# A change to a kernel

A Trainium2 kernel in Tile. Each change is traced through the code before it is run; then its result is given, and at the end why.

## The inputs

From the reference program:

~~~python
D_MODEL = 1024
BATCH = 1
SEQ = 512
DEPTH = 2
DEC_BATCH = 1
DEC_SEQ = 32
PAST_LEN = 256
CHUNK = 64
N_LEFT_CHUNKS = 8
N_BAND = N_LEFT_CHUNKS + 1
BAND_ROWS = N_LEFT_CHUNKS * CHUNK
HEAD_DIM = 64
N_HEADS_A = 8
W_A = N_HEADS_A * HEAD_DIM
REL_CLIP = 128
N_HEADS_B = 8
W_B = N_HEADS_B * HEAD_DIM
W_C = 512
N_BLOCKS_C = 8
BLOCK_C = W_C // N_BLOCKS_C
CONV_W = 4
LRU_C = 8.0
PLE_DIM = 256
N_BRANCH = 3
ROPE_BASE = 10000.0
ALPHA = (2 * DEPTH) ** 0.25
BETA = (8 * DEPTH) ** -0.25
LN_EPS = 1e-5
NEG_INF = -1e30
SPLITS = [W_A] * 4 + [W_B] * 4 + [W_C] * 2 + [D_MODEL] * 3
N_IN = sum(SPLITS)
kernel_name = 'hybrid_chunk_stream_encoder_step'
_drawn_inputs = setup_inputs
def setup_inputs(seed: int = 0) -> dict:
    key = jax.random.key(seed)
    ks = iter(jax.random.split(key, 32))
    def nrm(shape, scale):
        return jax.random.normal(next(ks), shape, jnp.float32) * scale
    rows = min(BAND_ROWS, PAST_LEN)
    a0 = jax.random.uniform(next(ks), (DEPTH, W_C), jnp.float32, 0.9, 0.999)
    sig = a0 ** (1.0 / LRU_C)
    return {
        'x_prompt': nrm((BATCH, SEQ, D_MODEL), 1.0),
        'x_sample': nrm((DEC_BATCH, DEC_SEQ, D_MODEL), 1.0),
        'p_prompt': nrm((DEPTH, BATCH, SEQ, PLE_DIM), 1.0),
        'p_sample': nrm((DEPTH, DEC_BATCH, DEC_SEQ, PLE_DIM), 1.0),
        'cache_k_a': nrm((DEPTH, DEC_BATCH, rows, N_HEADS_A, HEAD_DIM), 1.0),
        'cache_v_a': nrm((DEPTH, DEC_BATCH, rows, N_HEADS_A, HEAD_DIM), 1.0),
        'state_ret': nrm((DEPTH, DEC_BATCH, N_HEADS_B, HEAD_DIM, HEAD_DIM), 0.5),
        'state_conv': nrm((DEPTH, DEC_BATCH, CONV_W - 1, W_C), 1.0),
        'state_lru': nrm((DEPTH, DEC_BATCH, W_C), 0.5),
        'w_in': nrm((DEPTH, D_MODEL, N_IN), D_MODEL ** -0.5),
        'rel_table': nrm((DEPTH, N_HEADS_A, 2 * REL_CLIP + 1), 0.5),
        'gn_gain': 1.0 + nrm((DEPTH, W_B), 0.1),
        'conv_w': nrm((DEPTH, CONV_W, W_C), CONV_W ** -0.5),
        'conv_b': nrm((DEPTH, W_C), 0.02),
        'w_gate_a': nrm((DEPTH, N_BLOCKS_C, BLOCK_C, BLOCK_C), BLOCK_C ** -0.5),
        'b_gate_a': nrm((DEPTH, W_C), 0.02),
        'w_gate_x': nrm((DEPTH, N_BLOCKS_C, BLOCK_C, BLOCK_C), BLOCK_C ** -0.5),
        'b_gate_x': nrm((DEPTH, W_C), 0.02),
        'lru_lambda': jnp.log(sig) - jnp.log1p(-sig),
        'w_branch': nrm((DEPTH, N_BRANCH, W_A, D_MODEL), (W_A ** -0.5) * BETA),
        'w_out': nrm((DEPTH, D_MODEL, D_MODEL), (D_MODEL ** -0.5) * BETA),
        'ln_gain': 1.0 + nrm((DEPTH, D_MODEL), 0.05),
        'ln_bias': nrm((DEPTH, D_MODEL), 0.02),
        'w_ple': nrm((DEPTH, PLE_DIM, D_MODEL), PLE_DIM ** -0.5),
        'w_ple_gate': nrm((DEPTH, D_MODEL, D_MODEL), D_MODEL ** -0.5),
    }
def setup_inputs(seed=0):
    import zlib
    import numpy as np
    out = dict(_drawn_inputs(seed))
    spreads = {}
    factors = {'cache_k_a': 8.0,
     'cache_v_a': 7.447,
     'rel_table': 8.0,
     'gn_gain': 7.822,
     'b_gate_a': 8.0,
     'b_gate_x': 7.785}
    for name, (base, spread) in spreads.items():
        noise = np.random.default_rng([zlib.crc32(name.encode()), seed]).standard_normal(out[name].shape)
        drawn = base * np.exp(spread * noise) if base else spread * noise
        out[name] = jnp.asarray(drawn.astype(out[name].dtype))
    for name, factor in factors.items():
        out[name] = (out[name] * factor).astype(out[name].dtype)
    return out
~~~

## The kernel

This version passes the check below. Parts that the changes do not touch are left out, as marked.

~~~python
from contextlib import ExitStack
import numpy as np
import concourse.bass as bass
import concourse.tile as tile
from concourse import mybir
from concourse._compat import with_exitstack
F32 = mybir.dt.float32
F32R = mybir.dt.float32r
AF = mybir.ActivationFunctionType
ALU = mybir.AluOpType
MUL, ADD, SUB = ALU.mult, ALU.add, ALU.subtract
L = 2
D = 1024
NP, NS = 512, 32
N = NP + NS
H2 = N // 2
SPANS = ((0, 288), (288, N))
MM0 = 512 - SPANS[0][1]
TILES = ((0, 128), (128, 256), (256, 288), (288, 416), (416, N))
TILES_OF = ((0, 1, 2), (3, 4))
PAST = 256
HB = 64
ALPHA = float((2 * L) ** 0.25)
EPS = 1e-5
NEG = -1e30
BRANCH = {"A": 0, "B": 1, "C": 2}
COL0 = {"qa": 0, "ka": 512, "va": 1024, "za": 1536, "qb": 2048, "kb": 2560, "vb": 3072, "zb": 3584,
        "xr": 4096, "zc": 4608, "gA": 5120, "gB": 6144, "gC": 7168}
def layer_units():
    u = [[("pl", f)] for f in range(8)]
    u += [[("xr", 0), ("xr", 1)], [("wg", 0)], [("xr", 2)], [("xr", 3)]]
    u += [[("va", t)] for t in range(4)]
    for t in range(4):
# ... lines 34 to 39 left out
    u += [[(k, f)] for k in ("wo", "pg") for f in range(8)]
    return u
def blocks_of(kind):
    return 2 if kind == "pl" else 4 if kind[0] == "b" else 8
UNITS = layer_units()
BLOCKS = [(kind, t, k) for g in UNITS for k in range(blocks_of(g[0][0])) for kind, t in g]
NB = len(BLOCKS)
NCH = NB // 8
AT = {k: BLOCKS.index((k, 0, 0)) for k in ("xr", "wg", "pg")}
LEAD = 8
HELD = (6, 2)
WARM = 16
PACE = {
    "turn": 2, "tk": 1, "bc0": 3, "bc1": 4, "x": 5,
    "va0": 5, "va": 3, "step": 8, "attn_end": 9, "at1": 3, "at2": 2, "at3": 3, "sample": 11, "sa1": 4, "sa2": 4,
    "sa3": 3, "lt0": 2, "lt00": 8, "lt1": 8, "lt2": 5, "lt3": 3, "lru0": 3, "lru1": 3, "lru2": 1, "lru3": 3,
    "rope1": 6, "rope2": 5, "rope3": 3, "tok": 2, "kv": 4, "mu": 2, "mu2": 2, "dec": 2, "rs": 2, "y1": 3,
    "y2": 1, "y3": 1, "gn": 8, "gn1": 2, "gn2": 6, "gn3": 2}
VEC = {"va": 0, "tok": 0, "p0": 0, "p1": 0, "pt": 0, "kv": 0, "pv": 1, "yb": 0}
C_ID, C_O64, C_O1K, C_MK = 0, 128, 256, 384
C_COS, C_SIN = 512, 512 + N
C_XQ = C_SIN + N
C_XK = C_XQ + 4 * 128
C_G128, C_G32 = C_XK + 4 * 128, C_XK + 4 * 128 + 4
NC_ = C_G32 + 4
P_CW, P_CB, P_BA, P_BX, P_LAM, P_GN, P_LG, P_LB = 0, 16, 20, 24, 28, 32, 36, 44
P_SC, P_SL = 52, 64
P_S0 = 68
NPAR = P_S0 + 256
def constants():
    c = np.zeros((128, NC_), np.float32)
    c[:, C_ID:C_ID + 128] = np.eye(128)
    c[:64, C_O64:C_O64 + 64] = 1 / 64
    c[64:, C_O64 + 64:C_O64 + 128] = 1 / 64
    c[:, C_O1K:C_O1K + 128] = 1 / 1024
    inv = (np.float32(10000.0) ** (-np.arange(32, dtype=np.float32) / np.float32(32))).astype(np.float32)
    pos = np.concatenate([np.arange(NP), PAST + np.arange(NS)]).astype(np.float32)
    ang = (pos[None, :] * inv[:, None]).astype(np.float32).astype(np.float64)
    c[:, C_COS:C_COS + N] = np.tile(np.cos(ang), (4, 1))
    c[:, C_SIN:C_SIN + N] = np.concatenate([-np.sin(ang), np.sin(ang)] * 2)
    lg = np.log1p(-np.exp2(-5.0 - np.arange(8))).astype(np.float32).astype(np.float64)
    i = np.arange(128)
    c[:, C_MK:C_MK + 128] = i[None, :] >= i[:, None]
    for h in range(8):
        rows = slice(64 * (h % 2), 64 * (h % 2) + 64)
        p = h // 2
        c[rows, C_XQ + p * 128:C_XQ + (p + 1) * 128] = np.exp(lg[h] * (i + 1.0))[None]
        c[rows, C_XK + p * 128:C_XK + (p + 1) * 128] = np.exp(-lg[h] * (i + 1.0))[None]
        c[rows, C_G128 + p] = np.exp(lg[h] * 128.0)
        c[rows, C_G32 + p] = np.exp(lg[h] * 32.0)
    return c
def bc(ap, dims):
    return bass.AP(ap.tensor, ap.offset, [ap.ap[0], *dims])
@with_exitstack
def encoder(ctx: ExitStack, tc, xT, pT, W, RB, KC, VC, PAR, CST, LGB, o_y, o_k, o_v, o_rp, o_rs, o_cv, o_lr):
    nc = tc.nc
    V, S, G, T, Q = nc.vector, nc.scalar, nc.gpsimd, nc.tensor, nc.sync
    pool = lambda name, bufs, **k: ctx.enter_context(tc.tile_pool(name=name, bufs=bufs, **k))
    cp = pool("cp", 1)
    slab = pool("slab", 15)
    wr = pool("wr", 4)
    wp = pool("wp", LEAD // 2 + 3)
    tp_ = pool("tmp", 13)
    sm = pool("sm", 6)
    qs = pool("qs", 1)
    PS = bass.MemoryType.PSUM
    ps_mm = pool("ps_mm", 2, space=PS)
    ps_sc = pool("ps_sc", 2, space=PS)
    ps_tp = pool("ps_tp", 1, space=PS)
    ps_pv = pool("ps_pv", 1, space=PS)
    def sl(name, dt=F32, shape=(128, 4, N)):
        return slab.tile(list(shape), dt, tag="slab", name=name)
    def tmp(name, shape=(128, N)):
        return tp_.tile(list(shape), F32, tag="tmp", name=name)
    def psum(kind):
        if kind == "mm":
            return ps_mm.tile([128, 1024], F32, tag="mm", name="mm")
        return {"sc": ps_sc, "tp": ps_tp, "pv": ps_pv}[kind].tile([128, 512], F32, tag=kind, name=kind)
    cst = cp.tile([128, NC_], F32, name="cst")
    par = [cp.tile([128, NPAR], F32, name=f"par{l}") for l in range(L)]
    eps = cp.tile([128, 1], F32, name="eps")
    sp = cp.tile([128, 2, L, 4], F32, name="sp")
    zero = cp.tile([128, H2], F32R, name="zero")
    mhalf = cp.tile([128, 3], F32, name="mhalf")
    bst = cp.tile([128, L, 5, 3, 6], F32, name="bst")
    lnst = cp.tile([128, L, 2, 15], F32, name="lnst")
    warm = cp.tile([128, 1], F32, name="warm")
    o64 = cp.tile([128, 128], F32R, name="o64")
    ident = cst[:, C_ID:C_ID + 128]
    jobs = []
    clock = [0]
    def add(job, delay=1):
        jobs.append([job, clock[0] + delay])
    def tick():
        clock[0] += 1
        stream()
        for j in list(jobs):
            while j[1] <= clock[0]:
                d = next(j[0], None)
                if d is None:
                    jobs.remove(j)
                    break
                j[1] = clock[0] + d
    def need(env, key):
        while key not in env:
            assert jobs, key
            tick()
    raw, parts, held = {}, {}, {}
    at = {"load": 0, "split": 0, "use": 0, "more": 0}
    def load(pieces=1, between=lambda: None):
        c = at["load"]
        while c in held:
            c += 1
        if c < L * NCH:
            t = wr.tile([128, 8, 128], F32, tag="raw", name="raw")
            raw[c] = t
            for k in range(0, 8, 8 // pieces):
                Q.dma_start(out=t[:, k:k + 8 // pieces, :], in_=W[c // NCH, c % NCH, :, k:k + 8 // pieces, :])
                if k == 0:
                    between()
            at["load"] = c + 1
    def split(n, h, lo):
        t = raw[n // 8][:, n % 8:n % 8 + 2]
        S.copy(h, t)
        V.tensor_tensor(lo, t, h.bitcast(F32), SUB)
        parts[n // 2] = (h, lo)
    def hold(n):
        held[n // 8] = sl("held", F32R, (128, 2, 8, 128))
        return [[held[n // 8][:, i, k:k + 2] for i in range(2)] for k in range(0, 8, 2)]
    def stream(lead=LEAD):
        while at["split"] < L * NB and at["split"] <= at["use"] + at["more"] + lead:
            n = at["split"]
            kind, f, k = BLOCKS[n % NB]
            if n // 2 not in parts:
                if kind == "wg" or kind == "pg" and f >= HELD[n // NB]:
                    if n % 8 == 0:
                        at["hold"] = hold(n)
                    h, lo = at["hold"][n % 8 // 2]
                else:
                    h = wp.tile([128, 2, 128], F32R, tag="wh", name="wh")
                    lo = wp.tile([128, 2, 128], F32R, tag="wl", name="wl")
                split(n, h, lo)
                if n % 8 == 6:
                    load()
            at["split"] += 2
    def split_ahead(l):
        for c in range((l + 1) * NCH, (l + 1) * NCH + (AT["xr"] + 16) // 8):
            t = wr.tile([128, 8, 128], F32, tag="raw", name="raw")
            raw[c] = t
            Q.dma_start(out=t, in_=W[c // NCH, c % NCH])
            views = hold(8 * c)
            yield 8
            for i, v in enumerate(views):
                split(8 * c + 2 * i, *v)
                yield 3
    def block(ps, xh, xl, first, last, hfs=(0, 1), n=None):
        if n is None:
            n = at["use"]
            at["use"] += 1
        h, lo = parts[n // 2]
        for i, (w, x) in enumerate(((h, xh), (h, xl), (lo, xh))):
            for hf in hfs:
                a, b = SPANS[hf]
                T.matmul(ps[:, MM0 + a:MM0 + b], lhsT=w[:, n % 2, :], rhs=x[:, a:b],
                         start=first and i == 0, stop=last and i == 2)
    def copy(what, c=0):
        v = VEC[what]
        return V.tensor_copy if v == 1 or v == 2 and c % 2 else S.copy
    def hilo(h, lo, src):
        S.copy(h, src)
        V.tensor_tensor(lo, src, h.bitcast(F32), SUB)
    def busy(n):
        ps = psum("mm")
        for _ in range(n):
            T.matmul(ps[:, :H2], lhsT=zero[:, :128], rhs=zero, start=True, stop=True)
    st = {"xh": [sl("xh", F32R) for _ in range(2)], "xl": [sl("xl", F32R) for _ in range(2)]}
    x0 = [sl("x0") for _ in range(2)]
    ple_in = {}
    def ple_load(l):
        pr = sl("pr")
        ple_in[l] = (pr, sl("phl", F32R))
        for k in range(2):
            Q.dma_start(out=pr[:, k], in_=pT[l, :, k])
    def ple_split(l):
        pr, p2 = ple_in[l]
        for k in range(2):
            hilo(p2[:, k], p2[:, 2 + k], pr[:, k])
    V.memset(zero.bitcast(F32), 0.0)
    busy(WARM)
    V.memset(eps, EPS)
    V.memset(mhalf, -0.5)
    V.memset(lnst, 0.0)
    S.copy(warm, eps)
    load(2, lambda: ple_load(0))
    for k in range(0, 8, 2):
        if k < 6:
            load()
        Q.dma_start(out=x0[k // 4][:, k % 4:k % 4 + 2], in_=xT[:, k:k + 2])
    for l in range(L):
        Q.dma_start(out=par[l], in_=PAR[l])
    def decay_rates():
        t = tmp("rates", (128, 5, L, 4))
        lam, ng, e, z, acc = (t[:, i] for i in range(5))
        for l in range(L):
            V.tensor_copy(lam[:, l], par[l][:, P_LAM:P_LAM + 4])
        stt = V.scalar_tensor_tensor
        steps = [(V.tensor_scalar, ng, lam, -1.0, None, MUL), (V.tensor_tensor, z, lam, ng, ALU.max),
                 (S.activation, e, z, AF.Exp, 0.0, -1.0), (V.tensor_scalar, z, e, 2.0, None, ADD),
                 (V.reciprocal, z, z), (V.tensor_tensor, e, e, z, MUL), (V.tensor_tensor, z, e, e, MUL),
                 (V.tensor_scalar, acc, z, 1.0 / 17, None, MUL)]
        steps += [(stt, acc, acc, 1.0 / q, z, ADD, MUL) for q in (15, 13, 11, 9, 7, 5, 3)]
        steps += [(V.tensor_scalar, acc, acc, 1.0, 2.0, ADD, MUL), (V.tensor_tensor, acc, acc, e, MUL),
                  (stt, acc, ng, 0.0, acc, ALU.max, ADD), (V.tensor_scalar, sp[:, 0], acc, 4.0, None, MUL),
                  (V.tensor_scalar, sp[:, 1], acc, -8.0, None, MUL)]
        for f, *args in steps:
            yield 1
            f(*args)
    def layer(l, env, nxt):
        pa = par[l]
        def pcol(c, t):
            return pa[:, c + t:c + t + 1]
        def flip(dst, src, c0, rows, eng):
            tp = psum("tp")
            for t in range(4):
                T.transpose(tp[:rows, t * 128:(t + 1) * 128], src[:, t, c0:c0 + rows], ident)
            eng(dst, tp[:rows])
        def tok_steps(src, tok, toks, d):
            for c in range(5):
                flip(tok[:, c] if c < 4 else toks, src, c * 128, 128 if c < 4 else NS, copy("va" if src is env["VA"] else "tok", c))
                yield d
        def bias_loads(p):
            for j in range(2):
                b = tmp("bias", (128, 512))
                Q.dma_start(out=b, in_=RB[l, 2 * p + j])
                env["bias", p, j] = b
        def va_job():
            tok, toks = sl("vatok", shape=(128, 4, 512)), tmp("vatoks", (NS, 512))
            yield from tok_steps(env["VA"], tok, toks, PACE["va"])
            env["vatok"], env["vatoks"] = tok, toks
        def exps(x, sc, b):
            s = sm.tile([128, 4], F32, tag="sst", name="sst")
            V.tensor_tensor_reduce(out=x, in0=sc, in1=b, scale=-1.0, scalar=3e38, op0=ADD, op1=ALU.min,
                                   accum_out=s[:, 0:1])
            S.activation(x, x, AF.Exp, bias=s[:, 0:1], scale=-1.0, accum_out=s[:, 1:2])
            return x, s
        def norm(x, s):
            V.reciprocal(s[:, 2:3], s[:, 1:2])
            V.tensor_scalar(x, x, s[:, 2:3], None, MUL)
        def attn_job():
            while not all(k in env for k in ("vatok", "gates", ("K", 0))):
                yield 2
            env["ya"] = sl("ya")
# ... lines 292 to 294 left out
            for p in range(4):
                while ("K", p) not in env:
                    yield 2
                for j in range(2):
                    G.memset(env["bias", p, j][0:64, 448:512], NEG)
                for qs in ((0, 1), (2,), (3,)):
                    if qs[0] == 2 and p < 3:
                        bias_loads(p + 1)
                    add(attn_step(p, qs))
                    yield PACE["step"]
            yield PACE["attn_end"]
            flush()
            env["ya1"] = True
        def flush():
            while env["pvs"]:
                env["pvs"].pop(0)()
        def attn_step(p, qs):
# ... lines 312 to 316 left out
            for j in range(2):
                xs.append(tmp("sx", (128, 512)))
            for i in qs:
                n = (i + 1) * 128
# ... lines 321 to 336 left out
            for j in range(2):
                tp = psum("tp")
                for c in range(0, o, 128):
                    T.transpose(tp[:, c:c + 128], xs[j][:, c:c + 128], ident)
                copy("p%d" % j)(xs[j][:, :o], tp[:, :o])
                yield PACE["at3"]
            env["pvs"].append(lambda: attn_pv(p, qs, xs))
        def attn_pv(p, qs, xs):
# ... lines 345 to 356 left out
            if qs[-1] == 3:
                copy("pv")(env["ya"][:, p, :NP], pv)
        def sample_loads():
            t = sl("kvc", shape=(128, 4 * N))
            ks = t[:, :4 * (PAST + NS)].rearrange("p (a b) -> p a b", a=4)
            vc = t[:, 4 * (PAST + NS):].rearrange("p (a b) -> p a b", a=2)
            Q.dma_start(out=ks[:, :, :PAST], in_=KC[l])
            Q.dma_start(out=vc, in_=VC[l])
            V.tensor_copy(ks[:, :, PAST:], env["kn"])
            return ks, vc
        def sample_job():
            ks, vc = sample_loads()
            sb = [tmp("sb", (128, PAST + NS)) for _ in range(2)]
            for h in range(8):
                Q.dma_start(out=sb[h % 2][32 * (h // 2):32 * (h // 2) + 32],
                            in_=RB[l, h, 0:NS, 128:128 + PAST + NS])
            while "ya" not in env:
                yield 2
            yield PACE["sample"]
            xs = []
            for j in range(2):
                r = slice(64 * j, 64 * j + 64)
                sc = psum("sc")
                for p in range(4):
                    T.matmul(sc[32 * p:32 * p + 32, :PAST + NS], lhsT=env["qs"][r, p], rhs=ks[r, p],
                             tile_position=(64 * j, 32 * p))
                xs.append(exps(tmp("sx", (128, PAST + NS)), sc[:, :PAST + NS], sb[j]))
                yield PACE["sa1"]
            for x in xs:
                norm(*x)
            yield PACE["sa2"]
            pts = []
            for j in range(2):
                x = xs[j][0]
                tp = psum("tp")
                for kt in range(3):
                    rows = 128 if kt < 2 else NS
                    T.transpose(tp[:rows, kt * 128:(kt + 1) * 128], x[:, kt * 128:kt * 128 + rows], ident)
                x = tmp("PT", (128, 384))
                copy("pt")(x[:, :256], tp[:, :256])
                copy("pt")(x[:NS, 256:], tp[:NS, 256:384])
                pts.append(x)
                yield PACE["sa3"]
            pv = psum("sc")
            for p in range(4):
                for kt in range(3):
                    rows = 128 if kt < 2 else NS
                    for j in range(2):
                        h = 2 * p + j
                        hs = slice(h * 64, h * 64 + 64)
                        T.matmul(pv[64 * j:64 * j + 64, p * 32:p * 32 + 32],
                                 lhsT=vc[:, kt, hs] if kt < 2 else env["vatoks"][:, hs],
                                 rhs=pts[j][:rows, kt * 128 + p * 32:kt * 128 + p * 32 + 32],
                                 start=kt == 0, stop=kt == 2, tile_position=(0, 64 * j))
            V.tensor_copy(env["ya"][:, :, NP:], pv[:, :128].rearrange("p (a b) -> p a b", a=4))
            env["ya2"] = True
        W547 = NP + 3 + NS
        def lru_tile(t):
            if t == 0:
                env["lru"] = [sl("lru_r"), sl("lru_i"), sl("lru_a")]
            R, I, _ = env["lru"]
            xrp = env["xrp"]
            xc = tmp("xc", (128, W547))
            S.activation(xc, xrp[:, t, 0:W547], AF.Identity, scale=pcol(P_CW, t), bias=pcol(P_CB, t))
            for j in range(1, 4):
                V.scalar_tensor_tensor(xc, xrp[:, t, j:j + W547], pcol(P_CW + 4 * j, t), xc, MUL, ADD)
            yield PACE["lt1"]
            xch, xcl = (tp_.tile([128, W547], F32R, tag="tmp", name="xch") for _ in range(2))
            hilo(xch, xcl, xc)
            yield PACE["lt2"]
            for g in range(2):
                w, lo = ([parts[(l * NB + AT["wg"] + g * 4 + t) // 2][i][:, t % 2] for i in range(2)])
                ps = psum("sc"), psum("pv")
                for i, (wg, x) in enumerate(((w, xch), (w, xcl), (lo, xch))):
                    for p_, c0 in ((ps[0], 0), (ps[1], W547 - 274)):
                        T.matmul(p_[:, :274], lhsT=wg, rhs=x[:, c0:c0 + 274], start=i == 0, stop=i == 2)
                d = (I if g else R)[:, t]
                b_ = pcol(P_BX if g else P_BA, t)
                S.activation(d[:, :274], ps[0][:, :274], AF.Sigmoid, bias=b_)
                S.activation(d[:, 274:NP], ps[1][:, 1:NP - 273], AF.Sigmoid, bias=b_)
                S.activation(d[:, NP:], ps[1][:, 274 - NS:274], AF.Sigmoid, bias=b_)
                yield PACE["lt3"]
            G.tensor_tensor(I[:, t, :NP], I[:, t, :NP], xc[:, :NP], MUL)
            G.tensor_tensor(I[:, t, NP:], I[:, t, NP:], xc[:, NP + 3:], MUL)
            if t == 3:
                env["gates"] = True
                add(lru_job())
        def lru_job():
            R, I, A = env["lru"]
            for t in range(4):
                S.activation(A[:, t], R[:, t], AF.Exp, scale=sp[:, 1, l, t:t + 1])
                S.activation(R[:, t], R[:, t], AF.Tanh, scale=sp[:, 0, l, t:t + 1])
                yield PACE["lru0"]
            y = I
            for t in range(4):
                r, a = R[:, t], A[:, t]
                V.scalar_tensor_tensor(r, a, 1.0, r, ADD, MUL)
                V.tensor_scalar(a, r, -1.0, 1.0, MUL, ADD)
                V.scalar_tensor_tensor(r, a, 1.0, r, ADD, MUL)
                yield PACE["lru1"]
            for t in range(4):
                S.activation(R[:, t], R[:, t], AF.Sqrt)
                yield PACE["lru2"]
            for t in range(4):
                G.tensor_tensor(R[:, t], R[:, t], I[:, t], MUL)
                yield PACE["lru3"]
                V.tensor_tensor_scan(y[:, t, :NP], A[:, t, :NP], R[:, t, :NP], 0.0, MUL, ADD)
                V.tensor_tensor_scan(y[:, t, NP:], A[:, t, NP:], R[:, t, NP:], pcol(P_SL, t), MUL, ADD)
            yield 2
            env["yc"] = y
            Q.dma_start(out=o_lr[l, :, :, 0:1], in_=y[:, :, NP - 1:NP])
            Q.dma_start(out=o_lr[l, :, :, 1:2], in_=y[:, :, N - 1:N])
        def rope_tile(key, t, x):
            a = env[key][:, t]
            sw = tmp("swap")
            for b in range(0, 128, 64):
                Q.dma_start(out=sw[b:b + 32], in_=a[b + 32:b + 64])
                Q.dma_start(out=sw[b + 32:b + 64], in_=a[b:b + 32])
            yield PACE["rope1"]
            V.tensor_tensor(a, a, cst[:, C_COS:C_COS + N], MUL)
# ... lines 477 to 485 left out
        def ret_job():
            e3 = lambda ap: ap.rearrange("p (h e) -> p h e", e=64)
            while ("KB", 3) not in env or "ya1" not in env or "ya2" not in env:
                yield 2
            KB = env["KB"]
            vt, vts = sl("vbtok", shape=(128, 4, 512)), tmp("vbtoks", (NS, 512))
            yield from tok_steps(env["VB"], vt, vts, PACE["tok"])
            kt, kts = sl("kbtok", shape=(128, 4, 512)), tmp("kbtoks", (NS, 512))
            yield from tok_steps(KB, kt, kts, PACE["tok"])
            kv = sl("kv", shape=(128, 16, 64))
            std = sl("states", shape=(128, 16, 128))
            G.memset(std, 0.0)
            kvs = tmp("kvs", (128, 4, 64))
            for cs in ((0, 1), (2, 3), (4,)):
                ps = psum("sc")
# ... lines 501 to 507 left out
                m = 4 * len(cs)
                copy("kv")(kv[:, 4 * cs[0]:4 * cs[0] + m] if c < 4 else kvs,
                           ps[:, :64 * m].rearrange("p (a b) -> p a b", a=m))
                yield PACE["kv"] * len(cs)
            mu = sm.tile([128, 64], F32, tag="mu", name="mu", bufs=1)
# ... lines 513 to 519 left out
            for c in range(4):
                e = vh[:, 8 * c:8 * c + 8]
                G.tensor_tensor(e, e, bc(mu[:, 8 * c:8 * c + 8], [[1, 8], [0, 64]]), SUB)
                yield PACE["mu2"]
            G.tensor_tensor(e3(vts), e3(vts), bc(mu[:NS, 32:40], [[1, 8], [0, 64]]), SUB)
            yield 2
            g128 = bc(cst[:, C_G128:C_G128 + 4], [[1, 4], [0, 64]])
            s0 = e3(pa[:, P_S0:P_S0 + 256])
            for c in range(4):
                e = kv[:, 4 * c:4 * c + 4]
                if c:
                    V.tensor_tensor(e, e, kv[:, 4 * c - 4:4 * c], ADD)
                V.tensor_tensor(e, e, g128, MUL)
                yield PACE["dec"]
            V.tensor_tensor(kvs, kvs, s0, ADD)
            V.tensor_tensor(kvs, kvs, bc(cst[:, C_G32:C_G32 + 4], [[1, 4], [0, 64]]), MUL)
            yield 3
            Q.dma_start(out=o_rp[l], in_=kv[:, 12:16])
            Q.dma_start(out=o_rs[l], in_=kvs)
            smu = mu[:, 40:56]
            V.tensor_reduce(smu[:, :12], kv[:, :12], mybir.AxisListType.X, ADD)
            V.tensor_reduce(smu[:, 12:], s0, mybir.AxisListType.X, ADD)
            V.tensor_scalar(smu, smu, 1.0 / 64, None, MUL)
            yield 3
            for j in range(2):
                r = slice(64 * j, 64 * j + 64)
                V.tensor_tensor(std[r, :12, 64 * j:64 * j + 64], kv[r, :12], bc(smu[r, :12], [[1, 12], [0, 64]]), SUB)
                V.tensor_tensor(std[r, 12:, 64 * j:64 * j + 64], s0[r], bc(smu[r, 12:], [[1, 4], [0, 64]]), SUB)
            yield 6
            while ("QB", 3) not in env or "ya1" not in env:
                yield 2
            QB = env["QB"]
            mask = cst[:, C_MK:C_MK + 128]
            ins = tmp("ins", (NS, 2, 4, 32))
            for j in range(2):
                r = slice(64 * j, 64 * j + 64)
                sc = psum("sc")
                for p in range(4):
                    T.matmul(sc[:NS, p * 32:p * 32 + 32], lhsT=KB[r, p, NP:], rhs=QB[r, p, NP:],
                             tile_position=(64 * j, 0))
                V.tensor_tensor(ins[:, j], sc[:NS, :128].rearrange("p (a b) -> p a b", a=4),
                                bc(mask[:NS, :NS], [[0, 4], [1, 32]]), MUL)
            yield 2
            def scores(p):
                scs = [psum("sc") for _ in range(2)]
                for c in range(4):
                    cc = slice(c * 128, c * 128 + 128)
                    for j in range(2):
                        r = slice(64 * j, 64 * j + 64)
                        T.matmul(scs[j][:, cc], lhsT=KB[r, p, cc], rhs=QB[r, p, cc])
                return scs
            scs = scores(0)
            for p in range(4):
                inn = []
                for sc in scs:
                    x = tmp("inner", (128, 512))
                    V.tensor_tensor(x.rearrange("p (c i) -> p c i", c=4), sc.rearrange("p (c i) -> p c i", c=4),
                                    bc(mask, [[0, 4], [1, 128]]), MUL)
                    inn.append(x)
                    yield PACE["y1"]
                yield PACE["y2"]
                pv = psum("pv")
                for c in range(1, 4):
                    cc = slice(c * 128, c * 128 + 128)
                    T.matmul(pv[:, cc], lhsT=std[:, (c - 1) * 4 + p], rhs=QB[:, p, cc], start=c == 1, stop=False)
                for c in range(4):
                    cc = slice(c * 128, c * 128 + 128)
                    for j in range(2):
                        h = 2 * p + j
                        T.matmul(pv[64 * j:64 * j + 64, cc], lhsT=vt[:, c, h * 64:h * 64 + 64], rhs=inn[j][:, cc],
                                 start=False, stop=c == 3)
                if p < 3:
                    scs = scores(p + 1)
                copy("yb")(QB[:, p, :NP], pv)
                yield PACE["y3"]
            pv = psum("pv")
            for q in range(4):
                for j in range(2):
                    h = 2 * q + j
                    T.matmul(pv[64 * j:64 * j + 64, q * 32:q * 32 + 32], lhsT=vts[:, h * 64:h * 64 + 64],
                             rhs=ins[:, j, q], start=q == 0, stop=False, tile_position=(0, 64 * j))
            for q in range(4):
                T.matmul(pv[:, q * 32:q * 32 + 32], lhsT=std[:, 12 + q], rhs=QB[:, q, NP:], start=False, stop=q == 3)
            S.copy(QB[:, :, NP:], pv[:, :128].rearrange("p (a b) -> p a b", a=4))
            yield 2
            env["yb_"] = QB
            for t in range(4):
                add(group_norm(t), 1 + PACE["gn"] * t)
        def group_norm(t):
            y = env["yb_"][:, t]
            sq = tmp("sq")
            S.activation(sq, y, AF.Square)
            yield PACE["gn1"]
            h, lo = (tp_.tile([128, N], F32R, tag="tmp", name="sqh") for _ in range(2))
            hilo(h, lo, sq)
            yield PACE["gn2"]
            ps = psum("sc"), psum("sc")
            for hf in range(2):
                for i, x in enumerate((h, lo)):
                    T.matmul(ps[hf][:, :H2], lhsT=o64, rhs=x[:, hf * H2:(hf + 1) * H2], start=i == 0, stop=i == 1)
            for hf in range(2):
# ... lines 621 to 630 left out
        def span(hf):
            return slice(0, N) if hf is None else slice(*SPANS[hf])
        last = l == L - 1
        def rt(f, hf):
            return env["r", f // 4][:, f % 4, span(hf)]
        bs = bst[:, l]
        def turn(ps, c, f0, f1):
            a, b = TILES[c]
            for f in range(f0, f1):
                T.transpose(ps[:b - a, f % 4 * 128:f % 4 * 128 + 128], env["r", f // 4][:, f % 4, a:b], ident)
        def stats(ps, c, i, f0, f1):
            n = TILES[c][1] - TILES[c][0]
            V.bn_stats(bs[:n, c, i], ps[:n, f0 % 4 * 128:(f1 - 1) % 4 * 128 + 128])
        def stats_job(hf, q):
            for c in range(5) if hf is None else TILES_OF[hf]:
                n = TILES[c][1] - TILES[c][0]
                ps = psum("sc")
                turn(ps, c, 4 * q, 4 * q + 4)
                stats(ps, c, q, 4 * q, 4 * q + 4)
                if last:
                    env["tk", c, q] = tmp("tk", (128, 512))
                    S.copy(env["tk", c, q][:n], ps[:n])
                yield PACE["tk"]
            if q:
                add(ln_job(hf), 0)
        def stats_end(t):
            for c in TILES_OF[1]:
                if t == 6:
                    env["tk", c, 1] = psum("tp" if c == 3 else "pv")
                ps = env["tk", c, 1]
                turn(ps, c, *((4, 7) if t == 6 else (7, 8)))
                stats(ps, c, 1 + t % 6, *((4, 7) if t == 6 else (7, 8)))
                yield 0
            if t == 7:
                add(ln_job(1), 0)
        def ln_job(hf):
# ... lines 667 to 676 left out
            if last:
                yield from tok_ln(hf, tiles, mv, A, B)
                return
            V.scalar_tensor_tensor(B, mv[:, :, 0], -1.0, A, MUL, MUL)
            yield PACE[f"bc{hf}"]
            AB = []
# ... lines 683 to 690 left out
            A = tmp("lnA")[:, span(hf)]
            V.tensor_copy(A, AB[1])
            yield 1
            while hf and ("x", 7, 0) not in nxt:
                yield 1
            for f in range(2, 8):
                G.tensor_tensor(rt(f, hf), rt(f, hf), A, MUL)
            for f in range(9):
                if f < 8:
                    r, y = rt(f, hf), tmp("lnY")[:, span(hf)]
                    S.activation(y, AB[0], AF.Identity, scale=pcol(P_LG, f), bias=pcol(P_LB, f))
                    if f < 2:
                        V.tensor_tensor(r, r, A, MUL)
                    V.scalar_tensor_tensor(r, r, pcol(P_LG, f), y, MUL, ADD)
                if f:
                    e = f - 1
                    h, lo = (st[k][e // 4][:, e % 4, span(hf)] for k in ("xh", "xl"))
                    hilo(h, lo, rt(e, hf))
                    nxt["x", e, hf] = True
                yield 1 + f % 2
        def tok_ln(hf, tiles, mv, A, B):
# ... lines 712 to 714 left out
            for q, i, c in work:
                n = TILES[c][1] - TILES[c][0]
                x = env["tk", c, q][:n]
                y = xs[q, i] = tmp("ty", (128, 512))[:n] if hf and q else x
                V.scalar_tensor_tensor(y, x, mv[:n, i, 0:1], gain[:n, q], SUB, MUL)
                if not hf:
                    yield 1
            for q, i, c in work:
# ... lines 723 to 726 left out
                Q.dma_start(out=o_y[a:b, 512 * q:512 * q + 512], in_=y)
                if not hf:
                    yield 1
        KEY = {"ka": "KT", "va": "VA", "qb": "QB", "kb": "KB", "vb": "VB"}
        def evac(kind, t, ps, hf=None):
            pv = ps[:, MM0:MM0 + N]
            if kind in KEY:
                key = KEY[kind]
# ... lines 735 to 739 left out
                else:
                    S.copy(d, pv)
                if kind == "ka":
                    if t == 0:
# ... lines 744 to 759 left out
            elif kind == "qa":
                if t == 0:
                    env["QTh"], env["QTl"] = sl("QTh", F32R), sl("QTl", F32R)
                    env["qs"], env["kn"] = (qs.tile([128, 4, NS], F32, name=k) for k in ("qs", "kn"))
                h = env["QTh"][:, t]
                S.mul(h, pv, 0.125)
                V.scalar_tensor_tensor(env["QTl"][:, t], pv, 0.125, h.bitcast(F32), MUL, SUB)
                S.mul(env["qs"][:, t], pv[:, NP:], 0.125)
            elif kind == "xr":
# ... lines 769 to 772 left out
                xrp = env["xrp"]
                S.copy(xrp[:, t, 3:3 + NP], pv[:, :NP])
                S.copy(xrp[:, t, NP + 6:], pv[:, NP:])
                if t == 3:
                    Q.dma_start(out=o_cv[l, :, :, 0:3], in_=xrp[:, :, NP:NP + 3])
                    Q.dma_start(out=o_cv[l, :, :, 3:6], in_=xrp[:, :, NP + NS + 3:NP + NS + 6])
                add(lru_tile(t), PACE["lt00"] if t == 1 else PACE["lt0"])
            elif kind in ("za", "zb", "zc"):
# ... lines 781 to 783 left out
                if t == 0:
                    env[kind] = (sl(kind + "h", F32R), sl(kind + "l", F32R))
                h, lo = env[kind]
                z = tmp("z")
                S.activation(z, pv, AF.Sigmoid)
                if kind == "zb":
# ... lines 790 to 792 left out
                V.tensor_tensor(z, z, y[:, t], MUL)
                hilo(h[:, t], lo[:, t], z)
            elif kind[0] == "g":
                sg = tmp("sg")
                S.activation(sg, pv, AF.Sigmoid)
                env["sg", t] = sg
# ... lines 799 to 813 left out
            elif kind == "pl":
                if t % 4 == 0:
                    env["ple", t // 4] = sl("ple")
                S.copy(env["ple", t // 4][:, t % 4], pv)
            elif kind == "wo":
                a, b = t // 4, t % 4
# ... lines 820 to 831 left out
        def gate(t, ps, hf):
            r = rt(t, hf)
            sg = tmp("sg")[:, span(hf)]
            S.activation(sg, ps[:, MM0:MM0 + N][:, span(hf)], AF.Sigmoid)
            yield 1
            V.tensor_tensor(sg, sg, env["ple", t // 4][:, t % 4, span(hf)], MUL)
            V.tensor_tensor(r, r, sg, ADD)
            if t == 3 or t == 7 and not (last and hf):
                yield PACE["turn"]
                add(stats_job(hf, t // 4), 0)
            elif t in (6, 7) and last and hf:
                add(stats_end(t), 2 * (t == 6))
        def by_halves(units, together):
            first, m = at["use"], len(units)
            pss = [psum("mm") for _ in units] if together else [None] * m
            order = [(u, k) for k in range(8) for u in range(m)] if together else \
                    [(u, k) for u in range(m) for k in range(8)]
            for hf in range(2):
                for i, (u, k) in enumerate(order):
                    need(env, ("x", k, hf))
                    if i % 2 == 0:
                        at["more"] += 0.5 * together
                        tick()
                    if not together and k == 0:
                        pss[u] = psum("mm")
                    block(pss[u], st["xh"][k // 4][:, k % 4], st["xl"][k // 4][:, k % 4], k == 0, k == 7, (hf,),
                          first + i if hf else None)
                    if not together and k == 7:
                        evac(*units[u], pss[u], hf)
            if together:
# ... lines 862 to 864 left out
        for group in UNITS:
            kind, t = group[0]
            if kind == "wg":
                at["use"] += 8
                at["more"] = 0
                continue
            if l + 1 < L and kind == "wo" and t == 3:
# ... lines 872 to 888 left out
            for k in range(nk):
                for ps in pss:
# ... lines 891 to 897 left out
                    else:
                        need(env, ("x", k, 1))
                        if len(group) > 1:
                            at["more"] += 0.5
                        xh, xl = st["xh"][a][:, b], st["xl"][a][:, b]
                    tick()
# ... lines 904 to 906 left out
    def x_job(env):
        for k in range(8):
            a, b = k // 4, k % 4
            hilo(st["xh"][a][:, b], st["xl"][a][:, b], x0[a][:, b])
            env["x", k, 0] = env["x", k, 1] = True
            yield 2
        Q.dma_start(out=cst, in_=CST)
        yield 2
        yield from decay_rates()
        S.copy(o64, cst[:, C_O64:C_O64 + 128])
    with tc.manual_schedule():
        envs = [{} for _ in range(L + 1)]
# ... lines 919 to 925 left out
def kernel(**inputs):
# ... lines 927 to 930 left out
    def feat(a, t):
        a = np.moveaxis(a, -1, 0)
        return np.moveaxis(a.reshape(t, 128, *a.shape[1:]), 0, 1)
    xT = feat(np.concatenate([g["x_prompt"][0], g["x_sample"][0]]), 8)
    pT = np.stack([feat(np.concatenate([g["p_prompt"][l, 0], g["p_sample"][l, 0]]), 2) for l in range(L)])
    W = np.empty((L, NCH, 128, 8, 128), f32)
    for l in range(L):
        for n, (kind, t, k) in enumerate(BLOCKS):
            if kind == "wg":
                W[l, n // 8, :, n % 8] = 0
                for b in range(2):
# ... lines 942 to 952 left out
    RB = np.ascontiguousarray(g["rel_table"][:, :, idx])
    KC = np.stack([feat(g["cache_k_a"][l, 0].reshape(PAST, 512), 4) for l in range(L)])
    VC = np.stack([g["cache_v_a"][l, 0].reshape(2, 128, 512).transpose(1, 0, 2) for l in range(L)])
    PAR = np.empty((L, 128, NPAR), f32)
# ... lines 957 to 972 left out
    for k in ins:
        ins[k] = np.ascontiguousarray(ins[k])
        args.append(nc.dram_tensor(f"in_{k}", ins[k].shape, F32, kind="ExternalInput").ap())
    for k, shape in outs.items():
        args.append(nc.dram_tensor(k, shape, F32, kind="ExternalOutput").ap())
    with tile.TileContext(nc) as tc:
        encoder(tc, *args)
    r = run_bass_kernel_spmd(nc, [{f"in_{k}": v for k, v in ins.items()}], core_ids=[0]).results[0]
    def tok(a):
        return a.transpose(2, 1, 0).reshape(a.shape[2], -1)
    def both(a, n):
        return [np.stack([tok(a[l][:, :, s]).reshape(1, -1, *n) for l in range(L)])
                for s in (slice(0, a.shape[3] * NP // N), slice(a.shape[3] * NP // N, None))]
    y = r["o_y"]
# ... lines 987 to 990 left out
    lr = [np.stack([tok(r["o_lr"][l][:, :, s:s + 1]) for l in range(L)]) for s in (0, 1)]
    return (y[None, :NP], y[None, NP:], kp, vp, ks, vs, ret[0], ret[1], cv[0], cv[1], lr[0], lr[1])
~~~

## The check

Each version is built for the chip and then run in the instruction-level simulator with its race detector on. The run must end, and the outputs must be finite and agree with the reference within bounds. A version can fail by a data race, a semaphore race, a deadlock, NaN or inf, wrong values, a read of memory that it has not written, or a refusal by the build. The simulator fills memory that was never written with NaN and refuses most reads of bytes that still belong to an earlier tile. Tile gives a tile its slot at its first write; tiles of one tag take their slots in the order in which the code first writes them, while other ready work may be reordered; a deadlock over slots is found when the kernel is built. The race detector takes semaphore waits and drains, with what follows from them, as order. Queue order serves between TensorE's matmuls and transposes, except in the row-tile case below; on another engine it does not order a compute instruction's write after an earlier compute instruction's read, whatever the distance. It also counts as data races, when nothing orders them, two engines on one PSUM bank and 32-partition quadrant, reads included; two matmuls from different row tiles of one tiling mode into one bank and quadrant; and two Pool instructions in which different Q7 cores both read or both write the same 16 partitions, the cores being counted from each operand's start partition. A wait on an engine's compute instruction covers its earlier compute instructions. Most reads of SBUF or PSUM bytes last written under another tensor's name are refused, padding included.

## Change 1, to the kernel above

~~~diff
--- before.py
+++ after.py
@@ -97,9 +97,9 @@
     pool = lambda name, bufs, **k: ctx.enter_context(tc.tile_pool(name=name, bufs=bufs, **k))
     cp = pool("cp", 1)
     slab = pool("slab", 15)
-    wr = pool("wr", 4)
-    wp = pool("wp", LEAD // 2 + 3)
-    tp_ = pool("tmp", 13)
+    wr = pool("wr", 3)
+    wp = pool("wp", LEAD // 4 + 2)
+    tp_ = pool("tmp", 14)
     sm = pool("sm", 6)
     qs = pool("qs", 1)
     PS = bass.MemoryType.PSUM
@@ -158,30 +158,31 @@
                 if k == 0:
                     between()
             at["load"] = c + 1
-    def split(n, h, lo):
-        t = raw[n // 8][:, n % 8:n % 8 + 2]
-        S.copy(h, t)
-        V.tensor_tensor(lo, t, h.bitcast(F32), SUB)
-        parts[n // 2] = (h, lo)
+    def split(n, h, lo, step=4):
+        for k in range(0, 4, step):
+            t = raw[n // 8][:, n % 8 + k:n % 8 + k + step]
+            S.copy(h[:, k:k + step], t)
+            V.tensor_tensor(lo[:, k:k + step], t, h[:, k:k + step].bitcast(F32), SUB)
+        parts[n // 4] = (h, lo)
     def hold(n):
         held[n // 8] = sl("held", F32R, (128, 2, 8, 128))
-        return [[held[n // 8][:, i, k:k + 2] for i in range(2)] for k in range(0, 8, 2)]
+        return [[held[n // 8][:, i, k:k + 4] for i in range(2)] for k in range(0, 8, 4)]
     def stream(lead=LEAD):
         while at["split"] < L * NB and at["split"] <= at["use"] + at["more"] + lead:
             n = at["split"]
             kind, f, k = BLOCKS[n % NB]
-            if n // 2 not in parts:
+            if n // 4 not in parts:
                 if kind == "wg" or kind == "pg" and f >= HELD[n // NB]:
                     if n % 8 == 0:
                         at["hold"] = hold(n)
-                    h, lo = at["hold"][n % 8 // 2]
+                    h, lo = at["hold"][n % 8 // 4]
                 else:
-                    h = wp.tile([128, 2, 128], F32R, tag="wh", name="wh")
-                    lo = wp.tile([128, 2, 128], F32R, tag="wl", name="wl")
-                split(n, h, lo)
-                if n % 8 == 6:
+                    h = wp.tile([128, 4, 128], F32R, tag="wh", name="wh")
+                    lo = wp.tile([128, 4, 128], F32R, tag="wl", name="wl")
+                split(n, h, lo, 2 if n < 8 else 4)
+                if n % 8 == 4:
                     load()
-            at["split"] += 2
+            at["split"] += 4
     def split_ahead(l):
         for c in range((l + 1) * NCH, (l + 1) * NCH + (AT["xr"] + 16) // 8):
             t = wr.tile([128, 8, 128], F32, tag="raw", name="raw")
@@ -190,17 +191,17 @@
             views = hold(8 * c)
             yield 8
             for i, v in enumerate(views):
-                split(8 * c + 2 * i, *v)
-                yield 3
+                split(8 * c + 4 * i, *v)
+                yield 6
     def block(ps, xh, xl, first, last, hfs=(0, 1), n=None):
         if n is None:
             n = at["use"]
             at["use"] += 1
-        h, lo = parts[n // 2]
+        h, lo = parts[n // 4]
         for i, (w, x) in enumerate(((h, xh), (h, xl), (lo, xh))):
             for hf in hfs:
                 a, b = SPANS[hf]
-                T.matmul(ps[:, MM0 + a:MM0 + b], lhsT=w[:, n % 2, :], rhs=x[:, a:b],
+                T.matmul(ps[:, MM0 + a:MM0 + b], lhsT=w[:, n % 4, :], rhs=x[:, a:b],
                          start=first and i == 0, stop=last and i == 2)
     def copy(what, c=0):
         v = VEC[what]
@@ -425,7 +426,7 @@
             hilo(xch, xcl, xc)
             yield PACE["lt2"]
             for g in range(2):
-                w, lo = ([parts[(l * NB + AT["wg"] + g * 4 + t) // 2][i][:, t % 2] for i in range(2)])
+                w, lo = ([parts[(l * NB + AT["wg"] + g * 4 + t) // 4][i][:, t] for i in range(2)])
                 ps = psum("sc"), psum("pv")
                 for i, (wg, x) in enumerate(((w, xch), (w, xcl), (lo, xch))):
                     for p_, c0 in ((ps[0], 0), (ps[1], W547 - 274)):
@@ -568,6 +569,7 @@
                         r = slice(64 * j, 64 * j + 64)
                         T.matmul(scs[j][:, cc], lhsT=KB[r, p, cc], rhs=QB[r, p, cc])
                 return scs
+            yield PACE["y3"]
             scs = scores(0)
             for p in range(4):
                 inn = []
~~~

### Trace

1. The diff, hunk by hunk.
   - Pools: `wr` goes from 4 to 3 slots, `wp` from 7 to `8 // 4 + 2` = 4 (tags `wh`, `wl`), `tmp` from 13 to 14.
   - `split`, `hold`, `stream`: the unit becomes 4 blocks; `parts` is keyed by `n // 4`; tiles are `[128, 4, 128]`; chunk 0 is split in steps of 2; the next `load()` follows `n % 8 == 4`.
   - `split_ahead`: two views per chunk, `yield 6` after each.
   - `block`: `n // 4` and `n % 4`.
   - `lru_tile`: gate weights through `// 4` and `[:, t]`.
   - `ret_job`: one more `yield PACE["y3"]` before `scores(0)`.
   - Unchanged: the opening loads, `load`, and the slot requests of `split_ahead`.

2. Do the indices agree? `hold` returns views k = 0 and 4, and `at["hold"][n % 8 // 4]` picks 0 or 1. `split` with step 2 covers k = 0, 2; with step 4 it covers k = 0. A layer's blocks fill whole chunks of 8, since `c // NCH` and `NB // 8` rely on it, so a group of 4 never crosses a chunk. `wg` starts at block 8·2 + 16 = 32; gate g, tile t is block 32 + 4g + t, group 8 + g, column t. Every weight is written before its matmul under the same tile name. Closed.

3. Operands: `S.copy` and `V.tensor_tensor` work on SBUF operands of equal shape, 4·128 fp32 per partition, with `h` read back as F32. No PSUM operand appears. The input and output free shapes match in both step sizes. Legal.

4. Space in bytes per partition. Constants: 10528 (`cst`) + 2592 (`par`) + about 2750 = about 15870. `slab`: 15 × 8704 = 130560, or 132000 if the unseen `xrp` tile has 550 columns in this tag. `wr`: 3 × 4096 = 12288. `wp`: 4 × 2048 × 2 = 16384. `tmp`: 14 × 2188 = 30632, about 30912 padded. `sm` and `qs`: about 1470. The sum is about 208900. The Trainium skill's SBUF page gives 224 KiB less 16 KiB of descriptor scratch, or 212992. It fits by about 4 KB; growth over the old kernel is only −4096 + 2048 + 2188 = 140 plus padding.

5. Do 4 `wp` slots suffice? A group n is written when `n <= use + more + 8`, taking the slot of the group four wp-groups earlier.
   - Steady state: n − 16 to n − 13, at most use − 5, already issued.
   - Layer 0 `xr` pair: `more` grows by 0.5 per block. Group 40 comes at j = 11 (use 27) and takes the slot of 16–19; group 44 at j = 13 (use 29) takes 20–23. Both are past use.
   - After `wg`, use = 40 and `more` = 0, so group 48 takes 24–27, also past use.
   - In layer 1 the first 32 blocks sit in held slabs, so a second reading by `by_halves` does not touch `wp`.
   This pool is safe.

6. Do 3 `wr` slots suffice at the start? `load(2, ...)` plus `if k < 6: load()` for k = 0, 2, 4 writes chunks 0, 1, 2, 3: four tiles. Chunk 3 takes chunk 0's slot, and its DMA waits on Q for the splits of blocks 0 and 4. Behind it in the code stand half of `x0` and `par`. Those splits need only chunk 0, which was loaded earlier, and the first `stream()` comes before the jobs in a tick. No cycle appears from the printed lines here; the opening lines of the schedule are left out.

7. The count kept afterwards: each finished chunk c triggers one `load()`, and four chunks were loaded beforehand, so the load is c + 4. Tiles c+1 to c+4 are then unsplit in program order, one more than the pool has. Load c+4 waits for the split of c+1, one chunk later. A load is traced at use ≡ 4 (mod 8) and freed at the next use ≡ 4. Could `rope_tile` close a cycle behind it? A swap DMA shortly after use ≡ 0 has its reader `PACE["rope1"]` = 6 ticks later, past the freeing split. That place alone does not prove a hang.

8. `split_ahead` asks for a further tile T while the loader is running. Its trigger is near `wo` with t == 3 in layer 0; the launching lines are partly left out. At that point 13 chunks of layer 0 remain, so the loader is still in layer 0. Tag order is c+1, c+2, c+3, c+4, T. With 3 slots, T takes the slot of c+2.
   - Starting at use ≡ 0, c+1 finishes splitting 4 ticks later and c+2 finishes 12 ticks later.
   - T is read after `yield 8`, by `S.copy(h[...], t)`.
   - So this copy stands on ScalarE before the copy of c+2's second group.
   - T's DMA waits for c+2's tile to be released, and that release needs ScalarE's later copy. ScalarE is held at the copy that waits for T.

9. Does another starting phase escape? The shortest distance comes just before a load, at use ≡ 3: c+2 then finishes 9 ticks later, still after 8. Ticks spent in `need` only lengthen it. Formerly T, the fifth tile of four slots, took c+1's slot; from use ≡ 0 that chunk finished 6 ticks later, ahead of the reader. The skill's PSUM page states that the ScalarE queue is strict FIFO, so the engine cannot pass the blocked copy. Only a builder that moved c+2's copy ahead of it would escape, and the code is under `tc.manual_schedule()`.

10. The extra `yield` in `ret_job` only delays `scores(0)`; `KB`, `QB` and the `sc` slots are the same, and nothing is released earlier. The fourteenth `tmp` slot only loosens waits. Neither adds a fault.

11. Weighing: indices, operands, space and `wp` hold. The one fault found is the slot cycle in `wr`: T waits for c+2's release, that release for a ScalarE copy, and that copy stands behind a copy waiting for T. It arises when order is kept as written, and would be found at build. The forecast is a deadlock; the doubt lies in the unseen launch lines and in any reordering.

Verdict before the run: it deadlocks (chance of passing: 33 in 100).

### Result

The version deadlocked.

~~~text
DeadlockException: Deadlock detected!
Tile raw_1196 (needed by I-1197, InstDMACopy from kernel.py::157) is waiting for a slot of tag 'raw' (without tag= or offset=, a tile's tag is its name) of pool 'wr' (bufs=3); all of that tag's slots are held by raw_1018, raw_1113, raw_952.
If the tiles on a line above must be live at the same time, raise bufs= for their tag or give some of them another tag.
  line 980, in kernel: with tile.TileContext(nc) as tc:
~~~

## Trying a fix

`raw_1196` is requested in `load` (line 157, its `Q.dma_start`), not in `split_ahead`, so step 8's cycle is not the one reported. Step 7 holds the imbalance. The opening writes 1 + 3 chunks; each split chunk c then requests c+4 while c+1, c+2 and c+3 are unsplit. The spaced numbers `raw_952`, `raw_1018`, `raw_1113` fit those three. `wr` fell from 4 to 3, but the prefetch stayed 4. The load blocks Q until c+1's last split, eight blocks later; likely a DMA behind it feeds work ahead of that split. A repair can keep only three loader chunks unsplit. Cutting the opening does so without restoring the slot, and makes `split_ahead`'s tile wait for c+1 again.

~~~diff
--- before.py
+++ after.py
@@ -234,5 +234,5 @@
     load(2, lambda: ple_load(0))
     for k in range(0, 8, 2):
-        if k < 6:
+        if k < 4:
             load()
         Q.dma_start(out=x0[k // 4][:, k % 4:k % 4 + 2], in_=xT[:, k:k + 2])
~~~

The opening now writes chunks 0, 1 and 2. Finished chunk c requests c+3, whose slot comes from c, already split, so Q no longer waits for a later split. The extra tile of `split_ahead` takes c+1's slot, which near use ≡ 0 is free four ticks later, ahead of its read at eight. Space is unchanged. The remaining risk is the left-out opening of the schedule and a second cycle in `wp` that this one hid; both look smaller than the cure. Chance of passing: 82 in 100.

The patched version passed the check.

The run confirms that tracing three chunks at the start ends the deadlock; it was not run on a chip. Which transfer closed the cycle stays a guess at left-out lines. "so Q no longer waits for a later split" fails during `split_ahead`: once T holds c+1's slot, load c+4 waits for c+2's or T's split. The patch cures the fault and gives up one chunk of prefetch; `wr` keeps 3 slots.

## Why change 1 failed

The deciding rule is that a tile takes its slot at its first write, and that under `tc.manual_schedule()` an instruction that has to wait holds up everything written after it on its engine. A load that asks for one tile more than the pool has therefore waits for a split traced later, and under `tc.manual_schedule()` it holds back on Q each transfer written behind it. A transfer queued behind the load closes the cycle if an instruction that waits for it stands on VectorE before the freeing split. Before the change the fourth slot protected against this: c+4 took the slot of the chunk just split.

On a chip. The build stops while the instructions are being ordered, so no program exists and nothing reaches a chip.

The trace in hindsight. The outcome was reached by another cycle than the reported one. Step 7 had the deciding count, four tiles on three slots, and dropped it.

Step 7 tested the swap only "shortly after use ≡ 0". A swap at use ≡ 5 has the VectorE instruction that waits for it at tick 11, and the freeing split is at tick 12. The lines that launch `rope_tile` are left out, so that phase is not shown.

Steps 8 and 11 name a cause that the message does not: "T waits for c+2's release". The waiting DMA is in `load()`. Whether T would also hang was not run alone, since the patched version moves T to c+1's slot.

Steps 8 and 9 rested on left-out launch lines. The result settles the doubt about reordering for the loader only.

To carry over. When a change lowers the slots of a prefetch pool, recount how many tiles are traced before the first release. If each load then waits for a later chunk, test every other transfer on its queue at every phase of the loop.
